# A change to a kernel

A Trainium2 kernel in raw Bass. Each change is traced through the code before it is run; then its result is given, and at the end why.

## The inputs

From the reference program:

~~~python
D_MODEL = 1024
BATCH = 1
SEQ = 256
DEPTH = 1
HEAD_DIM = 64
N_FOX_HEADS = D_MODEL // 128
N_DIFF_HEADS = D_MODEL // 256
DIFF_V_DIM = 2 * HEAD_DIM
FOX_WIDTH = N_FOX_HEADS * HEAD_DIM
DIFF_QK_WIDTH = N_DIFF_HEADS * 2 * HEAD_DIM
DIFF_WIDTH = N_DIFF_HEADS * DIFF_V_DIM
MIX_WIDTH = FOX_WIDTH + DIFF_WIDTH
FOX_Q0 = 0
FOX_K0 = FOX_Q0 + FOX_WIDTH
FOX_V0 = FOX_K0 + FOX_WIDTH
FOX_F0 = FOX_V0 + FOX_WIDTH
DIFF_Q0 = FOX_F0 + N_FOX_HEADS
DIFF_K0 = DIFF_Q0 + DIFF_QK_WIDTH
DIFF_V0 = DIFF_K0 + DIFF_QK_WIDTH
IN_WIDTH = DIFF_V0 + DIFF_WIDTH
BLOCK_Q = 128
NUM_BUCKETS = 32
MAX_DISTANCE = 128
N_EXPERTS = 32
TOP_K = 4
D_FF = D_MODEL
SWIGLU_ALPHA = 1.702
SWIGLU_LIMIT = 7.0
MOE_BLOCK = 256
PLE_DIM = 256
NORM_EPS = 1e-6
NEG_INF = -1e30
kernel_name = 'hybrid_fox_diffattn_moe_ple'
_drawn_inputs = setup_inputs
def setup_inputs(seed: int = 0) -> dict:
    key = jax.random.key(seed)
    ks = jax.random.split(key, 26)
    f32 = jnp.float32
    nrm = lambda k, shape, s: jax.random.normal(k, shape, f32) * s
    gain = lambda k, shape: 1.0 + 0.02 * jax.random.normal(k, shape, f32)
    return {
        'x': nrm(ks[0], (BATCH, SEQ, D_MODEL), 1.0),
        'p': nrm(ks[1], (DEPTH, BATCH, SEQ, PLE_DIM), 1.0),
        'rel_bias': nrm(ks[2], (NUM_BUCKETS, N_DIFF_HEADS), 0.3),
        'g_attn': gain(ks[3], (DEPTH, D_MODEL)),
        'w_in': nrm(ks[4], (DEPTH, D_MODEL, IN_WIDTH), D_MODEL ** -0.5),
        'b_f': 3.0 + 0.5 * jax.random.normal(ks[5], (DEPTH, N_FOX_HEADS), f32),
        'g_fox_q': gain(ks[6], (DEPTH, HEAD_DIM)),
        'g_fox_k': gain(ks[7], (DEPTH, HEAD_DIM)),
        'g_diff_q': gain(ks[8], (DEPTH, HEAD_DIM)),
        'g_diff_k': gain(ks[9], (DEPTH, HEAD_DIM)),
        'lambda_q1': nrm(ks[10], (DEPTH, HEAD_DIM), 0.1),
        'lambda_k1': nrm(ks[11], (DEPTH, HEAD_DIM), 0.1),
        'lambda_q2': nrm(ks[12], (DEPTH, HEAD_DIM), 0.1),
        'lambda_k2': nrm(ks[13], (DEPTH, HEAD_DIM), 0.1),
        'g_subln': gain(ks[14], (DEPTH, DIFF_V_DIM)),
        'w_out': nrm(ks[15], (DEPTH, MIX_WIDTH, D_MODEL), MIX_WIDTH ** -0.5),
        'g_mlp': gain(ks[16], (DEPTH, D_MODEL)),
        'w_router': nrm(ks[17], (DEPTH, D_MODEL, N_EXPERTS), D_MODEL ** -0.5),
        'b_router': nrm(ks[18], (DEPTH, N_EXPERTS), 0.01),
        'w1': nrm(ks[19], (DEPTH, N_EXPERTS, D_MODEL, 2 * D_FF), D_MODEL ** -0.5),
        'b1': nrm(ks[20], (DEPTH, N_EXPERTS, 2 * D_FF), 0.01),
        'w2': nrm(ks[21], (DEPTH, N_EXPERTS, D_FF, D_MODEL), D_FF ** -0.5),
        'b2': nrm(ks[22], (DEPTH, N_EXPERTS, D_MODEL), 0.01),
        'g_ple': gain(ks[23], (DEPTH, D_MODEL)),
        'w_ple_gate': nrm(ks[24], (DEPTH, D_MODEL, D_MODEL), D_MODEL ** -0.5),
        'w_ple_proj': nrm(ks[25], (DEPTH, PLE_DIM, D_MODEL), PLE_DIM ** -0.5),
    }
def setup_inputs(seed=0):
    import zlib
    import numpy as np
    out = dict(_drawn_inputs(seed))
    spreads = {}
    factors = {'g_fox_q': 5.014,
     'g_fox_k': 5.149,
     'lambda_q1': 6.816,
     'g_subln': 2.746,
     'b1': 8.0,
     'b2': 8.0,
     'g_ple': 200.0,
     'b_router': 2.892}
    for name, (base, spread) in spreads.items():
        noise = np.random.default_rng([zlib.crc32(name.encode()), seed]).standard_normal(out[name].shape)
        drawn = base * np.exp(spread * noise) if base else spread * noise
        out[name] = __import__('jax').numpy.asarray(drawn.astype(out[name].dtype))
    for name, factor in factors.items():
        out[name] = (out[name] * factor).astype(out[name].dtype)
    return out
~~~

## The kernel

This version passes the check below. Parts that the changes do not touch are left out, as marked.

~~~python
import numpy as np
import concourse.bass as bass
from concourse import mybir
from concourse.alu_op_type import AluOpType as ALU
from contextlib import ExitStack
F32 = mybir.dt.float32
I32 = mybir.dt.int32
U32 = mybir.dt.uint32
ACT = mybir.ActivationFunctionType
X = mybir.AxisListType.X
P = 128
T = 256
TT = T // P
D = 1024
KD = D // P
FOX_HEADS, DIFF_HEADS, HD, DV = 8, 4, 64, 128
AUG = HD + 2
FOX_F0 = 3 * FOX_HEADS * HD
GROUP = 512
GROUP_COL = [0, 512, 1024, FOX_F0 + 8, FOX_F0 + 520, FOX_F0 + 1032]
UNITS = 12
QK_UNITS = [0, 1, 2, 3, 6, 7, 8, 9]
V_UNITS = [4, 5, 10, 11]
EPS = 1e-6
NEG = -1e30
LAM_INIT = 0.8 - 0.6 * 1.0
ALPHA, LIMIT = 1.702, 7.0
BUCKETS, VROW = 32, 384
E = 32
TOPK = 4
SLOTS = 64
MORE = T // SLOTS - 1
EXTRA = T * TOPK // SLOTS
ITEMS = E + EXTRA
COLS = ITEMS + 2
RING = 12
CH = 2048
EARLY = 5
ORDER = ([("proj", 0), ("cum", 0)]
         + [s for u in range(1, 5) for s in (("proj", u), ("qkT", u - 1))]
         + [("proj", 5), ("sc", 0), ("sc", 1)]
         + [("proj", 6), ("pt", 0), ("pt", 1), ("sc", 2), ("sc", 3)]
         + [("proj", 7), ("qkT", 6), ("pv", 0), ("pv", 1), ("pt", 2), ("pt", 3), ("sc", 4), ("sc", 5)]
         + [("proj", 8), ("qkT", 7), ("pv", 2), ("pv", 3), ("pt", 4), ("pt", 5), ("sc", 6), ("sc", 7)]
# ... lines 45 to 50 left out
def spread(ap, axis, n):
    dims = [list(d) for d in ap.ap]
    dims.insert(axis, [0, n])
    return bass.AP(ap.tensor, ap.offset, dims)
class Turns:
    def __init__(self, eng, sem):
        self.eng, self.sem, self.n, self.base = eng, sem, 0, 0
    def step(self, ins):
        ins.then_inc(self.sem, 1)
        self.n += 1
    def link(self, ins):
        self.step(ins)
        self.eng.wait_ge(self.sem, self.base + self.n)
def build(nc, a, out):
    with ExitStack() as ctx:
        def sb(name, shape, dt=F32):
            return ctx.enter_context(nc.sbuf_tensor(name, shape, dt))
        def sem(name):
            return ctx.enter_context(nc.semaphore(name))
        ring = sb("ring", [P, RING, CH])
        wide = sb("wide", [P, KD, D])
        hres = sb("hres", [P, TT, D])
        xn = sb("xn", [P, TT, D])
        aT = sb("aT", [P, KD, T])
        junk = aT[:, :, :].rearrange("p k t -> p (k t)").rearrange("p (h n) -> p h n", h=TT)
# ... lines 76 to 88 left out
        ssq, rstd, mhalf = cut(TT), cut(TT), cut(8)
# ... lines 90 to 120 left out
        S = [at(10528, VROW), at(10912, VROW), at(0, VROW), at(VROW, VROW)]
        PT = [at(11296, VROW), at(11680, VROW)]
        sq = at(12064, GROUP)
        b1r, b2r = at(1056, 2 * D), at(3104, D)
        pin, pT = at(3104, TT, 256), at(3616, TT, T)
        hT = at(0, 4, P)
        o = [4128]
        def take(*shape):
            v = at(o[0], *shape)
            o[0] += int(np.prod(shape))
            return v
        wp = take(TT, D)
# ... lines 133 to 140 left out
        M = take(TT, E)
# ... lines 142 to 146 left out
        mid_junk = at(5152, TT, D)
        bcol = at(672, 1)
        lT = at(712, T)
        halfsum = dms
# ... lines 151 to 153 left out
        Y = [ctx.enter_context(nc.psum_tensor(f"sum{i}", [P, 512], F32)) for i in range(4)]
        H = ctx.enter_context(nc.psum_tensor("hidden", [P, 1024], F32))
        GB = ctx.enter_context(nc.psum_tensor("tokens", [P, 512], F32))
        TB = ctx.enter_context(nc.psum_tensor("outputs", [P, 512], F32))
        B = Y + [H[:, 0:512], H[:, 512:1024], GB, TB]
        skew = nc.dram_tensor("skew", (P, DIFF_HEADS * VROW), F32, kind="Internal").ap()
        names = """consts_made mhalf_made gain_ones gain_scaled masked_bucket vec_loaded head_loaded wf_loaded router_loaded
            gcols_T gcols_ready vrow_T vrow_ready skew_stored t5_loaded
            sums_ready mean_ready pow_done xn_ready xT_done xT_ready
            fT_done fT_copied f_done z_ready fe_ready logf_ready cum_done c_ready lam_ready lam_exp
            proj_done sq_ready qk_scaled v_copied qk_ready turned turned_copied
            sc_done sc_masked sc_max exp_done comb_ready pt_done pt_copied pv_done pv_taken dsum_ready
            mixT_done mixT_copied wout_loaded out_done res_ready
            logitsT_done lT_ready logits_done top_ready mask_ready gate_exp ranks_done ranks_taken extra_ready byexpert_T byexpert_ready offs_done
            items_ready tables_done tables_ready iotas_made b_loaded b_used
            b1_cleared gt_cleared chunk_used sel_ready sg_ready expert_ready gath_done gath_taken glu_ready sig_ready
            hid_ready hT_done hT_taken out_taken sgt_done sgt_taken comb_done
            gate_loaded tail_loaded y_taken pT_done pT_ready pp_done gate_done sigmoid_ready gated y_final stored
            dve_turn act_turn pool_turn""".split()
        s = {n: sem(n) for n in names}
        x_loaded = [sem(f"x_loaded{i}") for i in range(TT)]
        win_loaded = [sem(f"win_loaded{i}") for i in range(RING)]
        chunk_loaded = [sem(f"chunk_loaded{i}") for i in range(RING)]
        w_in = a["w_in"][0]
        w1, w2 = a["w1"][0], a["w2"][0]
        def rows(ap):
            return ap.rearrange("(k p) n -> p k n", p=P)
        def unit_free(eng, u):
            if u in QK_UNITS:
                eng.wait_ge(s["qk_scaled"], QK_UNITS.index(u) + 1)
            else:
                eng.wait_ge(s["v_copied"], V_UNITS.index(u) + 1)
        turned_after, n_turned = {}, 0
        for step, i in ORDER:
# ... lines 188 to 194 left out
        def buf(i):
            return i % 2 if i < 8 else i % 4
        def first_buf(job):
            return job % 2 if job < 8 else 2 * (job % 2)
        def first_sum(job):
            return job % 2 if job < 8 else 2 * (job - 8)
        TRB = B[4:6]
        early = [wide[:, 2 * c:2 * c + 2, :].rearrange("p k n -> p (k n)") for c in range(4)]
        early.append(aT[:, :, :].rearrange("p k t -> p (k t)"))
        block = ctx.enter_context(nc.Block())
        @block.sync
        def _(sp):
            x, pe_in = a["x"][0], a["p"][0, 0]
            for tt in range(TT):
                sp.dma_start(hres[:, tt, :], x[tt * P:(tt + 1) * P, :]).then_inc(x_loaded[tt], 16)
            for c in range(RING):
                g, half = c // 2, c % 2
                if c == 0:
                    sp.wait_ge(s["vec_loaded"], 16 * 5)
                if c == 2:
                    sp.wait_ge(s["wf_loaded"], 16 * 2)
                    sp.wait_ge(s["head_loaded"], 16 * 11)
                src = rows(w_in[half * 512:(half + 1) * 512, GROUP_COL[g]:GROUP_COL[g] + GROUP])
                sp.dma_start(ring[:, c, :].rearrange("p (k n) -> p k n", k=4), src).then_inc(win_loaded[c], 16)
            sp.dma_start(wide[:, :, :], rows(a["w_out"][0])).then_inc(s["wout_loaded"], 16)
            def load(e, c, dst):
                if c < KD:
# ... lines 222 to 226 left out
            def load_item(e, before, chunks=range(RING)):
                for c in chunks:
                    before(c)
                    load(e, c, ring[:, c, :])
# ... lines 231 to 242 left out
            sp.dma_start(wp, rows(a["w_ple_proj"][0])).then_inc(s["tail_loaded"], 16)
            sp.dma_start(pin, pe_in.rearrange("(t p) n -> p t n", p=P)).then_inc(s["tail_loaded"], 16)
            for c in range(EARLY):
                sp.wait_ge(chunk_loaded[c], 32)
                sp.wait_ge(s["chunk_used"], c + 1)
                load(2, c, ring[:, c, :])
            load_item(1, lambda c: sp.wait_ge(s["chunk_used"], c + 1), range(EARLY, RING))
            load_item(2, lambda c: sp.wait_ge(s["chunk_used"], RING + c + 1), range(EARLY, RING))
            with sp.Fori(3, E) as e:
                load_item(e, lambda c: sp.wait_ge(s["chunk_used"], (e - 1) * RING + (c + 1)))
            sp.wait_ge(s["tables_ready"], 1)
            n = sp.value_load(ints[0:1, EXTRA:EXTRA + 1], min_val=0, max_val=EXTRA)
            with sp.If(n > 0):
                with sp.Fori(0, (n + 1) // 2 * 2) as i:
                    e = sp.value_load(ints[0:1, bass.ds(i, 1)], min_val=0, max_val=E - 1)
                    load_item(e, lambda c: sp.wait_ge(s["chunk_used"], (i + (E - 1)) * RING + (c + 1)))
            sp.wait_ge(s["chunk_used"], RING + EARLY)
            sp.dma_start(wide[:, :, :], rows(a["w_ple_gate"][0])).then_inc(s["gate_loaded"], 16)
            for q in range(4):
                tt, half = q // 2, q % 2
                sp.wait_ge(s["y_final"], q + 1)
                sp.dma_start(out[0, tt * P:(tt + 1) * P, half * 512:(half + 1) * 512],
                             xn[:, tt, half * 512:(half + 1) * 512]).then_inc(s["stored"], 16)
            sp.wait_ge(s["stored"], 64)
        @block.gpsimd
        def _(pool):
            g = nc.gpsimd
            tn = Turns(pool, s["pool_turn"])
            g.memset(mhalf, -0.5).then_inc(s["mhalf_made"], 1)
            g.memset(ident[:, :], 0.0).then_inc(s["pool_turn"], 1)
            g.memset(ones[:, :], 1.0).then_inc(s["pool_turn"], 1)
            g.memset(fmask, 0.0).then_inc(s["pool_turn"], 1)
            tn.n = 3
            pool.wait_ge(s["pool_turn"], 3)
            g.affine_select(out=ident[:, :], in_=ident[:, :], compare_op=ALU.not_equal, fill=1.0, base=0,
                            pattern=[[-1, P]], channel_multiplier=1).then_inc(s["consts_made"], 1)
            g.affine_select(out=upper[:, :], in_=ones[:, :], compare_op=ALU.is_ge, fill=0.0, base=0,
                            pattern=[[1, P]], channel_multiplier=-1).then_inc(s["consts_made"], 1)
            g.affine_select(out=fmask[:, P:T], in_=fmask[:, P:T], compare_op=ALU.is_ge, fill=NEG, base=0,
                            pattern=[[-1, P]], channel_multiplier=1).then_inc(s["consts_made"], 1)
            pows = {"norm": [(ssq[:, tt:tt + 1], rstd[:, tt:tt + 1]) for tt in range(TT)],
                    "qk": [(ms, qr)], "sub": [(dms, dr)]}
            k = 0
            def power(src, dst):
                nonlocal k
                k += 1
                pool.wait_ge(s["mean_ready"], k)
                g.tensor_tensor(dst, src, mhalf[:, 0:src.shape[1]], ALU.pow).then_inc(s["pow_done"], 1)
            for pair in pows["norm"]:
                power(*pair)
            pool.wait_ge(s["vrow_ready"], 1)
            pool.dma_start(skew[:, :].rearrange("p (h n) -> h p n", h=DIFF_HEADS),
                           spread(vrow[0:DIFF_HEADS, :], 1, P)).then_inc(s["skew_stored"], 16)
            n = DIFF_HEADS * VROW
            back = bass.AP(skew.tensor, skew.offset + P - 1, [[n - 1, P], [VROW, DIFF_HEADS], [1, T]])
            for step, i in ORDER:
                if (step, i) == ("proj", 6):
                    pool.wait_ge(s["skew_stored"], 16)
                    pool.dma_start(t5, back).then_inc(s["t5_loaded"], 16)
                if step == "proj" and i in QK_UNITS:
                    power(*pows["qk"][0])
                if step == "pv" and i >= 8:
                    power(*pows["sub"][0])
            pool.wait_ge(s["pv_done"], 12)
            pool.wait_ge(s["sc_masked"], 16)
            g.iota(iota1, [[1, SLOTS]], base=1, channel_multiplier=0,
                   allow_small_or_imprecise_dtypes=True).then_inc(s["iotas_made"], 1)
            g.iota(iotae, [[1, E]], base=0, channel_multiplier=0,
                   allow_small_or_imprecise_dtypes=True).then_inc(s["iotas_made"], 1)
            g.iota(iota16, [[1, EXTRA]], base=0, channel_multiplier=0,
                   allow_small_or_imprecise_dtypes=True).then_inc(s["iotas_made"], 1)
            g.iota(iotap, [[0, 1]], base=0, channel_multiplier=1,
                   allow_small_or_imprecise_dtypes=True).then_inc(s["iotas_made"], 1)
            g.memset(arena[:, 1056:4128], 0.0).then_inc(s["b1_cleared"], 1)
            g.memset(GT, 0.0).then_inc(s["gt_cleared"], 1)
            g.memset(outs, 0.0).then_inc(s["out_taken"], 2)
            g.memset(SGT, 0.0).then_inc(s["sgt_taken"], 1)
            for pair in pows["norm"]:
                power(*pair)
            for pair in pows["norm"]:
                power(*pair)
        @block.scalar
        def _(act):
# ... lines 326 to 334 left out
            def sums(tt, scratch):
                c.activation(scratch[:, tt, :], hres[:, tt, :], ACT.Square,
                             accum_out=ssq[:, tt:tt + 1]).then_inc(s["sums_ready"], 1)
# ... lines 338 to 356 left out
            def tr_copy(j, dst, src, scale):
                act.wait_ge(s["turned"], j + 1)
                c.activation(dst, src, ACT.Copy if isinstance(scale, float) else ACT.Identity,
                             scale=scale).then_inc(s["turned_copied"], 1)
            act.wait_ge(s["gain_scaled"], 1)
            j = 0
            for step, i in ORDER:
# ... lines 364 to 390 left out
                elif step == "pt":
                    if i >= 2:
                        act.wait_ge(s["pv_done"], i - 1)
                    tr_copy(j, PT[i % 2], TRB[j % 2][:, 0:VROW], 1.0)
                    j += 1
                elif step == "pv" and i >= 8:
                    act.wait_ge(s["pv_done"], i + 1)
                    act.wait_ge(s["pow_done"], powers_before[step, i])
                    for b in range(TT):
                        ins = c.activation(sq[:, b * DV:(b + 1) * DV], B[6 + i % 2][:, b * DV:(b + 1) * DV],
                                           ACT.Square, scale=rsum[:, first_sum(i), b:b + 1], accum_out=dms[:, b:b + 1])
                        ins.then_inc(s["dsum_ready"], 1)
                elif step == "mix":
                    for tt in range(TT):
                        tr_copy(j, aT[:, 4 * i:4 * i + 4, tt * P:(tt + 1) * P],
                                TRB[j % 2][:, :].rearrange("p (h t) -> p h t", h=4), gsub if i else 1.0)
                        j += 1
            act.dma_start(bcol[0:E, :], a["b_router"].rearrange("a p -> p a")).then_inc(s["router_loaded"], 16)
            for tt in range(TT):
                for half, dst in enumerate((halfsum, ssq)):
                    act.wait_ge(s["res_ready"], 2 * tt + half + 1)
                    cols = slice(half * 512, (half + 1) * 512)
                    c.activation(mid_junk[:, tt, cols], hres[:, tt, cols], ACT.Square,
                                 accum_out=dst[:, tt:tt + 1]).then_inc(s["sums_ready"], 1)
            for tt in range(TT):
                act.wait_ge(s["top_ready"], tt + 1)
                c.activation(e4[:, tt, :], mx8[:, tt, 0:TOPK], ACT.Exp, bias=nv0[:, tt:tt + 1],
                             accum_out=es[:, tt:tt + 1]).then_inc(s["gate_exp"], 1)
            act.wait_ge(s["tables_ready"], 1)
            n = act.value_load(ints[0:1, EXTRA:EXTRA + 1], min_val=0, max_val=EXTRA)
            with act.Fori(0, (n + 1) // 2 + E // 2) as p:
                for i in range(2):
                    act.wait_ge(s["glu_ready"], 2 * p + (i + 1))
                    c.activation(sig, glu, ACT.Sigmoid, scale=ALPHA).then_inc(s["sig_ready"], 1)
                    if i == 0:
                        act.wait_ge(s["sgt_done"], p + 1)
                        c.copy(SGT.rearrange("p a t -> p (a t)"), GB[:, :]).then_inc(s["sgt_taken"], 1)
                    act.wait_ge(s["hT_done"], 2 * p + (i + 1))
                    c.copy(hT.rearrange("p k c -> p (k c)"), TB[:, :]).then_inc(s["hT_taken"], 1)
                    act.wait_ge(s["chunk_used"], 2 * RING * p + (i + 1) * RING)
                    c.copy(outs[0:SLOTS, i, :], TB[0:SLOTS, :])
                    c.copy(outs[SLOTS:P, 1 - i, :], TB[SLOTS:P, :]).then_inc(s["out_taken"], 1)
            for tt in range(TT):
                act.wait_ge(s["y_taken"], 2 * tt + 2)
                sums(tt, junk)
            for q in range(4):
                act.wait_ge(s["gate_done"], q + 1)
                c.activation(ring[:, q, 0:512], Y[q][:, :], ACT.Sigmoid).then_inc(s["sigmoid_ready"], 1)
        @block.tensor
        def _(pe):
            mm, tr = nc.tensor.matmul, nc.tensor.transpose
            pe.wait_ge(s["consts_made"], 2)
            pe.wait_ge(s["vec_loaded"], 16 * 5)
            tr(B[0][:, 0:3 * KD], grow[0:3 * KD, :], ident[0:3 * KD, 0:3 * KD]).then_inc(s["gcols_T"], 1)
            pe.wait_ge(s["masked_bucket"], 1)
            mm(B[7][0:DIFF_HEADS, 0:VROW], relb[0:BUCKETS + 1, :], bucket[0:BUCKETS + 1, :],
               start=True, stop=True).then_inc(s["vrow_T"], 1)
            def turn_x(k, tt, banks):
                pe.wait_ge(s["xn_ready"], TT * k + tt + 1)
                for b in range(2):
                    for m in range(4):
                        ins = tr(banks[2 * tt + b][:, m * P:(m + 1) * P],
                                 xn[:, tt, (4 * b + m) * P:(4 * b + m + 1) * P], ident[:, :])
                    ins.then_inc(s["xT_done"], 1)
            for tt in range(TT):
                turn_x(0, tt, B[2:6])
# ... lines 457 to 468 left out
            def bank_turn():
                if j >= 2:
                    pe.wait_ge(s["turned_copied"], j - 1)
                return TRB[j % 2]
# ... lines 473 to 578 left out
            def turn_logits(tt):
                pe.wait_ge(s["lT_ready"], tt + 1)
                tr(B[5][:, T + tt * E:T + (tt + 1) * E], lT[0:E, tt * P:(tt + 1) * P],
                   ident[0:E, 0:E]).then_inc(s["logits_done"], 1)
# ... lines 583 to 593 left out
            turn_logits(1)
            pe.wait_ge(s["mask_ready"], 1)
            mm(B[2][:, 0:E], upper[:, :], M[:, 0, :], start=True, stop=True)
            mm(B[2][:, E:2 * E], ones[:, :], M[:, 0, :], start=True, stop=False)
            mm(B[3][0:E, 0:1], M[:, 0, :], ones[:, 0:1], start=True, stop=False)
            pe.wait_ge(s["mask_ready"], 2)
            mm(B[2][:, E:2 * E], upper[:, :], M[:, 1, :], start=False, stop=True)
            mm(B[3][0:E, 0:1], M[:, 1, :], ones[:, 0:1], start=False, stop=True).then_inc(s["ranks_done"], 1)
            def gather(b):
                for k in range(4):
                    for tt in range(TT):
                        ins = mm(GB[:, k * P:(k + 1) * P], xn[:, tt, (4 * b + k) * P:(4 * b + k + 1) * P],
                                 Sel[:, tt, :], start=(k == 0 and tt == 0), stop=(tt == 1), skip_group_check=True)
                ins.then_inc(s["gath_done"], 1)
            def combine():
                for q in range(4):
                    tt, half = q // 2, q % 2
                    ins = mm(Y[q][:, :], SGT[:, half, tt * P:(tt + 1) * P], outs[:, half, :],
                             start=False, stop=False, skip_group_check=True)
                ins.then_inc(s["comb_done"], 1)
            pe.wait_ge(s["ranks_taken"], 1)
            for q, table in enumerate((P1i, Gi)):
                for tt in range(TT):
                    ins = tr(B[4][0:E, q * T + tt * P:q * T + (tt + 1) * P], table[:, tt, 0:E], ident[:, :])
            ins.then_inc(s["byexpert_T"], 1)
            pe.wait_ge(s["extra_ready"], 1)
            mm(B[5][0:E, 0:1], upper[0:E, 0:E], extra[0:E, :], start=True, stop=True)
            mm(B[5][0:1, 1:2], ones[0:E, 0:1], extra[0:E, :], start=True, stop=True).then_inc(s["offs_done"], 1)
            pe.wait_ge(s["sel_ready"], 1)
            gather(0)
            pe.wait_ge(s["b_loaded"], 32)
            pe.wait_ge(s["byexpert_ready"], 1)
            for q in range(4):
                tt, half = q // 2, q % 2
                ins = mm(Y[q][:, :], GT[:, tt * P:(tt + 1) * P], b2r[:, half * 512:(half + 1) * 512],
                         start=True, stop=False, skip_group_check=True)
            ins.then_inc(s["b_used"], 1)
            pe.wait_ge(s["items_ready"], 1)
            w = EXTRA + 2
# ... lines 633 to 645 left out
            def pair(p, first=False):
                def chunk(c, i):
                    return early[c] if first and i == 1 and c < EARLY else ring[:, c, :]
                for i in range(2):
                    if i == 0:
                        pe.wait_ge(s["expert_ready"], p + 1)
                    for g in range(2):
                        for u in range(2):
                            c0 = u * D + g * 512
                            mm(H[u * SLOTS:(u + 1) * SLOTS, g * 512:(g + 1) * 512],
                               expert1[:, i * SLOTS:(i + 1) * SLOTS], b1r[:, c0:c0 + 512], start=True, stop=False)
                    for k in range(KD):
                        if i == 0 and k % 4 == 0:
                            pe.wait_ge(s["gath_taken"], 2 * p + (k // 4 + 1))
                        pe.wait_ge(chunk_loaded[k], (2 * p + (i + 1)) * 16)
                        for g in range(2):
                            for u in range(2):
                                c0 = u * D + g * 512
                                ins = mm(H[u * SLOTS:(u + 1) * SLOTS, g * 512:(g + 1) * 512],
                                         xsel[:, k, i * SLOTS:(i + 1) * SLOTS], chunk(k, i)[:, c0:c0 + 512],
                                         start=False, stop=(k == KD - 1))
                        ins.then_inc(s["chunk_used"], 1)
                    if i == 0:
                        pe.wait_ge(s["out_taken"], 2 * p + 2)
                        pe.wait_ge(s["sgt_taken"], p + 1)
                        combine()
                        pe.wait_ge(s["sg_ready"], p + 1)
                        for v in range(2):
                            for tt in range(TT):
                                ins = tr(GB[:, (2 * v + tt) * P:(2 * v + tt + 1) * P],
                                         SG[:, tt, v * SLOTS:v * SLOTS + P], ident[:, :])
                        ins.then_inc(s["sgt_done"], 1)
                    else:
                        pe.wait_ge(s["sel_ready"], p + 2)
                        pe.wait_ge(s["sgt_taken"], p + 2)
                        gather(0)
                    pe.wait_ge(s["hid_ready"], 2 * p + (i + 1))
                    if i:
                        pe.wait_ge(s["out_taken"], 2 * p + 3)
                    for k in range(4):
                        ins = tr(TB[:, k * P:(k + 1) * P], prod[:, k * P:(k + 1) * P], ident[:, :])
                    ins.then_inc(s["hT_done"], 1)
                    if i:
                        pe.wait_ge(s["gath_taken"], 2 * p + 3)
                        gather(1)
                    pe.wait_ge(s["hT_taken"], 2 * p + (i + 1))
                    for k in range(KD):
                        c = KD + k // 2
                        if k % 2 == 0:
                            pe.wait_ge(chunk_loaded[c], (2 * p + (i + 1)) * 16)
                        for u in range(2):
                            c0 = (k % 2) * D + (u ^ i) * 512
                            ins = mm(TB[u * SLOTS:(u + 1) * SLOTS, :],
                                     hT[:, k % 4, (k // 4) * SLOTS:(k // 4 + 1) * SLOTS], chunk(c, i)[:, c0:c0 + 512],
                                     start=(k == 0), stop=(k == KD - 1))
                        if k % 2:
                            ins.then_inc(s["chunk_used"], 1)
            pair(0, first=True)
            with pe.Fori(1, pairs) as p:
                pair(p)
            pe.wait_ge(s["tail_loaded"], 32)
            pe.wait_ge(s["gath_taken"], pairs * 2 + 2)
            for k in range(2):
                for tt in range(TT):
                    ins = tr(GB[:, k * T + tt * P:k * T + (tt + 1) * P], pin[:, tt, k * P:(k + 1) * P], ident[:, :])
            ins.then_inc(s["pT_done"], 1)
            pe.wait_ge(s["out_taken"], pairs * 2 + 2)
            pe.wait_ge(s["sgt_taken"], pairs + 1)
            combine()
            pe.wait_ge(s["pT_ready"], 1)
            for q in range(4):
                tt, half = q // 2, q % 2
                for k in range(2):
                    ins = mm(B[4 + q][:, :], pT[:, k, tt * P:(tt + 1) * P], wp[:, k, half * 512:(half + 1) * 512],
                             start=(k == 0), stop=(k == 1))
            ins.then_inc(s["pp_done"], 1)
            for tt in range(TT):
                turn_x(2, tt, Y)
            pe.wait_ge(s["gate_loaded"], 16)
            for q in range(4):
                tt, half = q // 2, q % 2
                pe.wait_ge(s["xT_ready"], 8 + max(q + 1, 2 * tt + 2))
                for k in range(KD):
                    ins = mm(Y[q][:, :], aT[:, k, tt * P:(tt + 1) * P], wide[:, k, half * 512:(half + 1) * 512],
                             start=(k == 0), stop=(k == KD - 1))
                ins.then_inc(s["gate_done"], 1)
        @block.vector
        def _(dve):
            v = nc.vector
            tn = Turns(dve, s["dve_turn"])
            v.memset(gains, 1.0).then_inc(s["gain_ones"], 1)
            v.memset(relb[BUCKETS:BUCKETS + 1, :], NEG).then_inc(s["masked_bucket"], 1)
            n_pow = 0
            def request(ins):
                nonlocal n_pow
                n_pow += 1
                ins.then_inc(s["mean_ready"], 1)
            def mean(dst, src, n):
                request(v.tensor_scalar(dst, src, 1.0 / n, EPS, ALU.mult, ALU.add))
            def norm_mean(k, tt):
                sq_sum = ssq[:, tt:tt + 1]
                if k == 1:
                    dve.wait_ge(s["sums_ready"], TT + 2 * tt + 1)
                    part = halfsum[:, tt:tt + 1]
                    tn.link(v.tensor_scalar(part, part, 1.0 / D, EPS, ALU.mult, ALU.add))
                    dve.wait_ge(s["sums_ready"], TT + 2 * tt + 2)
                    request(v.scalar_tensor_tensor(out=sq_sum, in0=sq_sum, scalar=1.0 / D, in1=part,
                                                   op0=ALU.mult, op1=ALU.add))
                else:
                    dve.wait_ge(s["sums_ready"], (3 * TT if k else 0) + tt + 1)
                    mean(sq_sum, sq_sum, D)
            def norm_rows(k, tt):
                dve.wait_ge(s["pow_done"], n_pow)
                v.tensor_scalar(xn[:, tt, :], hres[:, tt, :], rstd[:, tt:tt + 1], None,
                                ALU.mult).then_inc(s["xn_ready"], 1)
            def norm_cols(k, tt, banks):
                for b in range(2):
                    dve.wait_ge(s["xT_done"], 4 * k + 2 * tt + b + 1)
                    v.tensor_tensor(aT[:, 4 * b:4 * b + 4, tt * P:(tt + 1) * P],
                                    banks[2 * tt + b][:, :].rearrange("p (k t) -> p k t", k=4),
                                    spread(gcols[:, KD * k + 4 * b:KD * k + 4 * b + 4], 2, P),
                                    ALU.mult).then_inc(s["xT_ready"], 1)
            def head_constants():
                dve.wait_ge(s["head_loaded"], 16 * 11)
                tn.link(v.tensor_tensor(lamp, lamv[:, 0:4:2, :], lamv[:, 1:4:2, :], ALU.mult))
                v.tensor_reduce(lam[:, 0:2], lamp, X, ALU.add).then_inc(s["lam_ready"], 1)
                v.tensor_scalar(gq66[0:HD], gq66[0:HD], HD ** -0.5, None, ALU.mult)
                v.tensor_scalar(gq2, gq2, HD ** -0.5, None, ALU.mult)
                v.tensor_scalar(gsub, gsub, 1.0 - LAM_INIT, None, ALU.mult).then_inc(s["gain_scaled"], 1)
# ... lines 775 to 778 left out
            v.tensor_copy(gcols[:, :], B[0][:, 0:3 * KD]).then_inc(s["gcols_ready"], 1)
# ... lines 780 to 783 left out
            v.tensor_copy(fT[0:8, :], B[6][0:8, 0:T]).then_inc(s["fT_copied"], 1)
# ... lines 785 to 789 left out
            v.tensor_tensor(zn, z, zn, ALU.min).then_inc(s["z_ready"], 1)
# ... lines 791 to 796 left out
            v.tensor_tensor(logf, zlow, ze, ALU.subtract).then_inc(s["logf_ready"], 1)
# ... lines 798 to 838 left out
                    v.tensor_tensor(w[:, P:VROW], bank[:, P:VROW], bias, ALU.add).then_inc(s["sc_masked"], 1)
# ... lines 840 to 878 left out
                v.tensor_tensor(h, B[q][:, :], h, ALU.add).then_inc(s["res_ready"], 1)
# ... lines 880 to 889 left out
                v.tensor_scalar(nv0[:, tt:tt + 1], m8[:, 0:1], -1.0, None, ALU.mult).then_inc(s["top_ready"], 1)
# ... lines 891 to 895 left out
                v.tensor_reduce(M[:, tt, :], o4.rearrange("p j e -> p e j"), X, ALU.add).then_inc(s["mask_ready"], 1)
# ... lines 897 to 926 left out
            def of_pair(table, i):
                cols = table[:, :, bass.ds(i, 2)]
                return spread(cols, 3, SLOTS)
            def four(t, n):
                return t[:, :, 0:n * SLOTS].rearrange("p t (i c) -> p t i c", i=n)
            def select(i):
                v.tensor_tensor(four(Sel, 2), spread(spread(iota1, 1, 2), 1, TT), of_pair(P1i, i),
                                ALU.is_equal).then_inc(s["sel_ready"], 1)
# ... lines 935 to 938 left out
            def bias_of(i):
                v.tensor_copy(expert1.rearrange("p (i c) -> p i c", i=2),
                              spread(Eall[:, bass.ds(i, 2)], 2, SLOTS)).then_inc(s["expert_ready"], 1)
            def take_tokens(b):
                v.tensor_tensor(xsel[:, 4 * b:4 * b + 4, :], GB[:, :].rearrange("p (k c) -> p k c", k=4),
                                spread(gcols[:, KD + 4 * b:KD + 4 * b + 4], 2, P),
                                ALU.mult).then_inc(s["gath_taken"], 1)
# ... lines 946 to 949 left out
            v.tensor_reduce(extra[0:E], over[0:E], X, ALU.add).then_inc(s["extra_ready"], 1)
# ... lines 951 to 954 left out
            v.tensor_copy(arena[0:E, 0:2 * T], B[4][0:E, :]).then_inc(s["byexpert_ready"], 1)
# ... lines 956 to 968 left out
            for r in range(MORE):
# ... lines 970 to 972 left out
                if r < MORE - 1:
                    tn.link(ins)
            ins.then_inc(s["items_ready"], 1)
            weigh(0)
            bias_of(0)
            dve.wait_ge(s["gath_done"], 1)
            take_tokens(0)
            dve.wait_ge(s["tables_done"], 1)
            w = EXTRA + 2
            v.tensor_copy(P1i[:, :, E:COLS], TB[:, 0:TT * w].rearrange("p (t i) -> p t i", t=TT))
            v.tensor_copy(Gi[:, :, E:COLS], TB[:, TT * w:2 * TT * w].rearrange("p (t i) -> p t i", t=TT))
            v.tensor_copy(ints[0:1, 0:EXTRA], TB[0:1, 4 * w:4 * w + EXTRA]).then_inc(s["tables_ready"], 1)
            dve.wait_ge(s["gath_done"], 2)
            take_tokens(1)
            dve.wait_ge(s["tables_ready"], 1)
            n = dve.value_load(ints[0:1, EXTRA:EXTRA + 1], min_val=0, max_val=EXTRA)
            pairs = (n + 1) // 2 + E // 2
            before, per = tn.n, 4
            with dve.Fori(0, pairs) as p:
                tn.base, tn.n = p * per + before, 0
                for i in range(2):
                    dve.wait_ge(s["chunk_used"], 2 * RING * p + (i * RING + KD))
                    v.tensor_scalar(glu, H[:, 0:1024:2], LIMIT, None, ALU.min).then_inc(s["glu_ready"], 1)
                    tn.link(v.tensor_scalar(lin, H[:, 1:1024:2], -LIMIT, LIMIT, ALU.max, ALU.min))
                    tn.link(v.scalar_tensor_tensor(out=lin, in0=lin, scalar=1.0, in1=glu, op0=ALU.add,
                                                   op1=ALU.mult))
                    dve.wait_ge(s["sig_ready"], 2 * p + (i + 1))
                    v.tensor_tensor(prod, lin, sig, ALU.mult).then_inc(s["hid_ready"], 1)
                    if i == 0:
                        select(2 * p + 2)
                        dve.wait_ge(s["sel_ready"], p + 2)
                        dve.wait_ge(s["sgt_done"], p + 1)
                        weigh(2 * p + 2)
                    else:
                        bias_of(2 * p + 2)
                        for b in range(2):
                            dve.wait_ge(s["gath_done"], 2 * p + (b + 3))
                            take_tokens(b)
                assert tn.n == per
            dve.wait_ge(s["pT_done"], 1)
            v.tensor_copy(pT, GB[:, :].rearrange("p (k t) -> p k t", k=2)).then_inc(s["pT_ready"], 1)
            dve.wait_ge(s["comb_done"], pairs + 1)
            for q in range(4):
                tt, half = q // 2, q % 2
                h = hres[:, tt, half * 512:(half + 1) * 512]
                v.tensor_tensor(h, Y[q][:, :], h, ALU.add).then_inc(s["y_taken"], 1)
            for tt in range(TT):
                norm_mean(2, tt)
                norm_rows(2, tt)
            for tt in range(TT):
                norm_cols(2, tt, Y)
            dve.wait_ge(s["pp_done"], 1)
            for q in range(4):
                tt, half = q // 2, q % 2
                g = ring[:, q, 0:512]
                dve.wait_ge(s["sigmoid_ready"], q + 1)
                v.tensor_tensor(g, B[4 + q][:, :], g, ALU.mult).then_inc(s["gated"], 1)
                dve.wait_ge(s["gated"], q + 1)
                v.tensor_tensor(xn[:, tt, half * 512:(half + 1) * 512], g,
                                hres[:, tt, half * 512:(half + 1) * 512], ALU.add).then_inc(s["y_final"], 1)
INPUTS = ["x", "p", "rel_bias", "g_attn", "w_in", "b_f", "g_fox_q", "g_fox_k", "g_diff_q", "g_diff_k",
          "lambda_q1", "lambda_k1", "lambda_q2", "lambda_k2", "g_subln", "w_out", "g_mlp", "w_router", "b_router",
          "w1", "b1", "w2", "b2", "g_ple", "w_ple_gate", "w_ple_proj"]
def bucket_table():
    table = np.zeros((BUCKETS + 1, VROW), np.float32)
    exact = BUCKETS // 2
# ... lines 1039 to 1048 left out
def kernel(**inputs):
# ... lines 1050 to 1055 left out
    for name, v in named.items():
        arrays[f"in_{name}"] = v
        args[name] = nc.dram_tensor(f"in_{name}", v.shape, mybir.dt.from_np(v.dtype), kind="ExternalInput").ap()
    out = nc.dram_tensor("out_dram", (1, T, D), F32, kind="ExternalOutput").ap()
# ... lines 1060 to 1062 left out
~~~

## The check

Each version is built for the chip and then run in the instruction-level simulator with its race detector on. The run must end, and the outputs must be finite and agree with the reference within bounds. A version can fail by a data race, a semaphore race, a deadlock, NaN or inf, wrong values, a read of memory that it has not written, or a refusal by the build. The simulator fills memory that was never written with NaN and refuses most reads of bytes that still belong to an earlier tile. The race detector takes semaphore waits and drains, with what follows from them, as order. Queue order serves between TensorE's matmuls and transposes, except in the row-tile case below; on another engine it does not order a compute instruction's write after an earlier compute instruction's read, whatever the distance. It also counts as data races, when nothing orders them, two engines on one PSUM bank and 32-partition quadrant, reads included; two matmuls from different row tiles of one tiling mode into one bank and quadrant; and two Pool instructions in which different Q7 cores both read or both write the same 16 partitions, the cores being counted from each operand's start partition. A wait on an engine's compute instruction covers its earlier compute instructions. Most reads of SBUF or PSUM bytes last written under another tensor's name are refused, padding included.

## Change 1, to the kernel above

~~~diff
--- before.py
+++ after.py
@@ -35,6 +35,8 @@
 COLS = ITEMS + 2
 RING = 12
 CH = 2048
+PLE_PAIR = 8
+PARTS = [(0, 0, 512), (0, 512, 512), (1, 0, 512), (1, 512, 256), (1, 768, 256)]
 EARLY = 5
 ORDER = ([("proj", 0), ("cum", 0)]
          + [s for u in range(1, 5) for s in (("proj", u), ("qkT", u - 1))]
@@ -167,8 +169,8 @@
             logitsT_done lT_ready logits_done top_ready mask_ready gate_exp ranks_done ranks_taken extra_ready byexpert_T byexpert_ready offs_done
             items_ready tables_done tables_ready iotas_made b_loaded b_used
             b1_cleared gt_cleared chunk_used sel_ready sg_ready expert_ready gath_done gath_taken glu_ready sig_ready
-            hid_ready hT_done hT_taken out_taken sgt_done sgt_taken comb_done
-            gate_loaded tail_loaded y_taken pT_done pT_ready pp_done gate_done sigmoid_ready gated y_final stored
+            hid_ready hT_done hT_taken out_taken sgt_done sgt_taken y_done
+            gate_loaded tail_loaded y_taken pT_done pT_ready pp_done pp_taken ple_ready gate_done sigmoid_ready gated y_final stored
             dve_turn act_turn pool_turn""".split()
         s = {n: sem(n) for n in names}
         x_loaded = [sem(f"x_loaded{i}") for i in range(TT)]
@@ -199,6 +201,8 @@
         def first_sum(job):
             return job % 2 if job < 8 else 2 * (job - 8)
         TRB = B[4:6]
+        def gate_bank(tt, c0, n):
+            return B[4 + 2 * tt + c0 // 512][:, c0 % 512:c0 % 512 + n]
         early = [wide[:, 2 * c:2 * c + 2, :].rearrange("p k n -> p (k n)") for c in range(4)]
         early.append(aT[:, :, :].rearrange("p k t -> p (k t)"))
         block = ctx.enter_context(nc.Block())
@@ -258,12 +262,10 @@
                     load_item(e, lambda c: sp.wait_ge(s["chunk_used"], (i + (E - 1)) * RING + (c + 1)))
             sp.wait_ge(s["chunk_used"], RING + EARLY)
             sp.dma_start(wide[:, :, :], rows(a["w_ple_gate"][0])).then_inc(s["gate_loaded"], 16)
-            for q in range(4):
-                tt, half = q // 2, q % 2
+            for q, (tt, c0, n) in enumerate(PARTS):
                 sp.wait_ge(s["y_final"], q + 1)
-                sp.dma_start(out[0, tt * P:(tt + 1) * P, half * 512:(half + 1) * 512],
-                             xn[:, tt, half * 512:(half + 1) * 512]).then_inc(s["stored"], 16)
-            sp.wait_ge(s["stored"], 64)
+                sp.dma_start(out[0, tt * P:(tt + 1) * P, c0:c0 + n], xn[:, tt, c0:c0 + n]).then_inc(s["stored"], 16)
+            sp.wait_ge(s["stored"], 16 * len(PARTS))
         @block.gpsimd
         def _(pool):
             g = nc.gpsimd
@@ -406,12 +408,14 @@
                                 TRB[j % 2][:, :].rearrange("p (h t) -> p h t", h=4), gsub if i else 1.0)
                         j += 1
             act.dma_start(bcol[0:E, :], a["b_router"].rearrange("a p -> p a")).then_inc(s["router_loaded"], 16)
-            for tt in range(TT):
-                for half, dst in enumerate((halfsum, ssq)):
-                    act.wait_ge(s["res_ready"], 2 * tt + half + 1)
-                    cols = slice(half * 512, (half + 1) * 512)
-                    c.activation(mid_junk[:, tt, cols], hres[:, tt, cols], ACT.Square,
-                                 accum_out=dst[:, tt:tt + 1]).then_inc(s["sums_ready"], 1)
+            def half_sums(ready, scratch):
+                for tt in range(TT):
+                    for half, dst in enumerate((halfsum, ssq)):
+                        act.wait_ge(s[ready], 2 * tt + half + 1)
+                        cols = slice(half * 512, (half + 1) * 512)
+                        c.activation(scratch[:, tt, cols], hres[:, tt, cols], ACT.Square,
+                                     accum_out=dst[:, tt:tt + 1]).then_inc(s["sums_ready"], 1)
+            half_sums("res_ready", mid_junk)
             for tt in range(TT):
                 act.wait_ge(s["top_ready"], tt + 1)
                 c.activation(e4[:, tt, :], mx8[:, tt, 0:TOPK], ACT.Exp, bias=nv0[:, tt:tt + 1],
@@ -430,12 +434,10 @@
                     act.wait_ge(s["chunk_used"], 2 * RING * p + (i + 1) * RING)
                     c.copy(outs[0:SLOTS, i, :], TB[0:SLOTS, :])
                     c.copy(outs[SLOTS:P, 1 - i, :], TB[SLOTS:P, :]).then_inc(s["out_taken"], 1)
-            for tt in range(TT):
-                act.wait_ge(s["y_taken"], 2 * tt + 2)
-                sums(tt, junk)
-            for q in range(4):
+            half_sums("y_taken", ring[:, 5:7, 0:D])
+            for q, (tt, c0, n) in enumerate(PARTS):
                 act.wait_ge(s["gate_done"], q + 1)
-                c.activation(ring[:, q, 0:512], Y[q][:, :], ACT.Sigmoid).then_inc(s["sigmoid_ready"], 1)
+                c.activation(ring[:, q, 0:n], gate_bank(tt, c0, n), ACT.Sigmoid).then_inc(s["sigmoid_ready"], 1)
         @block.tensor
         def _(pe):
             mm, tr = nc.tensor.matmul, nc.tensor.transpose
@@ -605,12 +607,13 @@
                         ins = mm(GB[:, k * P:(k + 1) * P], xn[:, tt, (4 * b + k) * P:(4 * b + k + 1) * P],
                                  Sel[:, tt, :], start=(k == 0 and tt == 0), stop=(tt == 1), skip_group_check=True)
                 ins.then_inc(s["gath_done"], 1)
-            def combine():
+            def combine(last=False):
                 for q in range(4):
                     tt, half = q // 2, q % 2
                     ins = mm(Y[q][:, :], SGT[:, half, tt * P:(tt + 1) * P], outs[:, half, :],
                              start=False, stop=False, skip_group_check=True)
-                ins.then_inc(s["comb_done"], 1)
+                    if last:
+                        ins.then_inc(s["y_done"], 1)
             pe.wait_ge(s["ranks_taken"], 1)
             for q, table in enumerate((P1i, Gi)):
                 for tt in range(TT):
@@ -701,32 +704,39 @@
                         if k % 2:
                             ins.then_inc(s["chunk_used"], 1)
             pair(0, first=True)
-            with pe.Fori(1, pairs) as p:
+            with pe.Fori(1, PLE_PAIR + 1) as p:
                 pair(p)
             pe.wait_ge(s["tail_loaded"], 32)
-            pe.wait_ge(s["gath_taken"], pairs * 2 + 2)
+            pe.wait_ge(s["gath_taken"], PLE_PAIR * 2 + 4)
             for k in range(2):
                 for tt in range(TT):
                     ins = tr(GB[:, k * T + tt * P:k * T + (tt + 1) * P], pin[:, tt, k * P:(k + 1) * P], ident[:, :])
             ins.then_inc(s["pT_done"], 1)
-            pe.wait_ge(s["out_taken"], pairs * 2 + 2)
-            pe.wait_ge(s["sgt_taken"], pairs + 1)
-            combine()
             pe.wait_ge(s["pT_ready"], 1)
             for q in range(4):
                 tt, half = q // 2, q % 2
+                if q >= 2:
+                    pe.wait_ge(s["pp_taken"], q - 1)
                 for k in range(2):
-                    ins = mm(B[4 + q][:, :], pT[:, k, tt * P:(tt + 1) * P], wp[:, k, half * 512:(half + 1) * 512],
-                             start=(k == 0), stop=(k == 1))
-            ins.then_inc(s["pp_done"], 1)
-            for tt in range(TT):
-                turn_x(2, tt, Y)
+                    ins = mm(B[4 + half][:, :], pT[:, k, tt * P:(tt + 1) * P],
+                             wp[:, k, half * 512:(half + 1) * 512], start=(k == 0), stop=(k == 1))
+                ins.then_inc(s["pp_done"], 1)
+            pe.wait_ge(s["pp_taken"], 4)
+            with pe.Fori(PLE_PAIR + 1, pairs) as p:
+                pair(p)
+            pe.wait_ge(s["out_taken"], pairs * 2 + 2)
+            pe.wait_ge(s["sgt_taken"], pairs + 1)
+            combine(last=True)
+            pe.wait_ge(s["gath_taken"], pairs * 2 + 2)
+            turn_x(2, 0, Y)
             pe.wait_ge(s["gate_loaded"], 16)
-            for q in range(4):
-                tt, half = q // 2, q % 2
-                pe.wait_ge(s["xT_ready"], 8 + max(q + 1, 2 * tt + 2))
+            for q, (tt, c0, n) in enumerate(PARTS):
+                if q == 1:
+                    turn_x(2, 1, Y)
                 for k in range(KD):
-                    ins = mm(Y[q][:, :], aT[:, k, tt * P:(tt + 1) * P], wide[:, k, half * 512:(half + 1) * 512],
+                    if k % 4 == 0:
+                        pe.wait_ge(s["xT_ready"], 8 + 2 * tt + k // 4 + 1)
+                    ins = mm(gate_bank(tt, c0, n), aT[:, k, tt * P:(tt + 1) * P], wide[:, k, c0:c0 + n],
                              start=(k == 0), stop=(k == KD - 1))
                 ins.then_inc(s["gate_done"], 1)
         @block.vector
@@ -744,15 +754,16 @@
                 request(v.tensor_scalar(dst, src, 1.0 / n, EPS, ALU.mult, ALU.add))
             def norm_mean(k, tt):
                 sq_sum = ssq[:, tt:tt + 1]
-                if k == 1:
-                    dve.wait_ge(s["sums_ready"], TT + 2 * tt + 1)
+                if k:
+                    before = (2 * k - 1) * TT + 2 * tt
+                    dve.wait_ge(s["sums_ready"], before + 1)
                     part = halfsum[:, tt:tt + 1]
                     tn.link(v.tensor_scalar(part, part, 1.0 / D, EPS, ALU.mult, ALU.add))
-                    dve.wait_ge(s["sums_ready"], TT + 2 * tt + 2)
+                    dve.wait_ge(s["sums_ready"], before + 2)
                     request(v.scalar_tensor_tensor(out=sq_sum, in0=sq_sum, scalar=1.0 / D, in1=part,
                                                    op0=ALU.mult, op1=ALU.add))
                 else:
-                    dve.wait_ge(s["sums_ready"], (3 * TT if k else 0) + tt + 1)
+                    dve.wait_ge(s["sums_ready"], tt + 1)
                     mean(sq_sum, sq_sum, D)
             def norm_rows(k, tt):
                 dve.wait_ge(s["pow_done"], n_pow)
@@ -988,7 +999,7 @@
             n = dve.value_load(ints[0:1, EXTRA:EXTRA + 1], min_val=0, max_val=EXTRA)
             pairs = (n + 1) // 2 + E // 2
             before, per = tn.n, 4
-            with dve.Fori(0, pairs) as p:
+            def pair(p):
                 tn.base, tn.n = p * per + before, 0
                 for i in range(2):
                     dve.wait_ge(s["chunk_used"], 2 * RING * p + (i * RING + KD))
@@ -1009,27 +1020,41 @@
                             dve.wait_ge(s["gath_done"], 2 * p + (b + 3))
                             take_tokens(b)
                 assert tn.n == per
+            with dve.Fori(0, PLE_PAIR + 1) as p:
+                pair(p)
             dve.wait_ge(s["pT_done"], 1)
             v.tensor_copy(pT, GB[:, :].rearrange("p (k t) -> p k t", k=2)).then_inc(s["pT_ready"], 1)
-            dve.wait_ge(s["comb_done"], pairs + 1)
+            aside = junk[:, 0, :]
             for q in range(4):
                 tt, half = q // 2, q % 2
+                dst = wp[:, 1, :] if tt else aside
+                dve.wait_ge(s["pp_done"], 4 if tt else q + 1)
+                v.tensor_copy(dst[:, half * 512:(half + 1) * 512], B[4 + half][:, :]).then_inc(s["pp_taken"], 1)
+            dve.wait_ge(s["pp_taken"], 2)
+            v.tensor_copy(wp[:, 0, :], aside).then_inc(s["ple_ready"], 1)
+            with dve.Fori(PLE_PAIR + 1, pairs) as p:
+                pair(p)
+            def add_experts(q):
+                tt, half = q // 2, q % 2
                 h = hres[:, tt, half * 512:(half + 1) * 512]
+                dve.wait_ge(s["y_done"], q + 1)
                 v.tensor_tensor(h, Y[q][:, :], h, ALU.add).then_inc(s["y_taken"], 1)
-            for tt in range(TT):
-                norm_mean(2, tt)
-                norm_rows(2, tt)
+            for q in range(3):
+                add_experts(q)
+            norm_mean(2, 0)
+            add_experts(3)
+            norm_rows(2, 0)
+            norm_mean(2, 1)
+            norm_rows(2, 1)
             for tt in range(TT):
                 norm_cols(2, tt, Y)
-            dve.wait_ge(s["pp_done"], 1)
-            for q in range(4):
-                tt, half = q // 2, q % 2
-                g = ring[:, q, 0:512]
+            dve.wait_ge(s["ple_ready"], 1)
+            for q, (tt, c0, n) in enumerate(PARTS):
+                g = ring[:, q, 0:n]
                 dve.wait_ge(s["sigmoid_ready"], q + 1)
-                v.tensor_tensor(g, B[4 + q][:, :], g, ALU.mult).then_inc(s["gated"], 1)
+                v.tensor_tensor(g, wp[:, tt, c0:c0 + n], g, ALU.mult).then_inc(s["gated"], 1)
                 dve.wait_ge(s["gated"], q + 1)
-                v.tensor_tensor(xn[:, tt, half * 512:(half + 1) * 512], g,
-                                hres[:, tt, half * 512:(half + 1) * 512], ALU.add).then_inc(s["y_final"], 1)
+                v.tensor_tensor(xn[:, tt, c0:c0 + n], g, hres[:, tt, c0:c0 + n], ALU.add).then_inc(s["y_final"], 1)
 INPUTS = ["x", "p", "rel_bias", "g_attn", "w_in", "b_f", "g_fox_q", "g_fox_k", "g_diff_q", "g_diff_k",
           "lambda_q1", "lambda_k1", "lambda_q2", "lambda_k2", "g_subln", "w_out", "g_mlp", "w_router", "b_router",
           "w1", "b1", "w2", "b2", "g_ple", "w_ple_gate", "w_ple_proj"]
~~~

### Trace

1. The hunks, in order.
- Constants: `PLE_PAIR = 8`, and `PARTS` with five output pieces, the last two 256 columns wide.
- Semaphores: `comb_done` goes; `y_done`, `pp_taken` and `ple_ready` come.
- `gate_bank` maps a piece onto `B[4..7]`, which are the two H halves, GB and TB.
- SP stores five pieces, with `stored` to 80.
- ACT: `half_sums` is made a function and reused with scratch `ring[:, 5:7, 0:D]`; there are five sigmoids reading `gate_bank`.
- PE: `combine(last)`; the pair loop splits after pair 8, with the PLE projection between on GB, `B[4]` and `B[5]`; the gate matmuls go to `gate_bank`, and `turn_x(2, 1, Y)` sits after piece 0.
- DVE: `norm_mean(2, ...)` takes the two-half path; the loop splits; the projection is evacuated into `aside` (aT) and `wp`; `add_experts` and the tail are reordered.

2. Loop split on PE and DVE. PE runs pair 0, then 1..8, then 9..pairs-1. DVE runs 0..8, then 9..pairs-1. Since `pairs = (n + 1) // 2 + 16`, it is at least 16, so the second loops make at least 7 trips. SP and ACT keep absolute counts in their own loops, and no count inside `pair` changes. The split agrees on both sides.

3. Is GB free for the `pin` transposes? `gath_taken` is 2 before pair 0 and gains 2 per pair, so it is 2 + 18 = 20 after pair 8. PE waits for `PLE_PAIR * 2 + 4` = 20. ACT's GB copy of pair 8 is behind `sgt_taken >= p + 2`, waited for before `gather(0)`. DVE then reads GB into `pT` after `pT_done`, and PE waits for `pT_ready` before going on. GB is closed.

4. Are `B[4]` and `B[5]` free mid-loop? DVE's H reads of pair 8, i = 1 precede `hid_ready` 18, which PE waited for. By hand:
- q=0 writes B[4], `pp_done` 1. q=1 writes B[5], `pp_done` 2.
- q=2 needs `pp_taken` 1, meaning B[4] has been copied. q=3 needs `pp_taken` 2.
- DVE copies q=0 at 1 and q=1 at 2, then q=2 and q=3 at `pp_done` 4.

While DVE reads B[5] for q=1, PE may write B[4], another bank. Pair 9 starts only behind `pe.wait_ge(s["pp_taken"], 4)`. No bank is shared here.

5. `wp` is both matmul operand and destination. `wp[:, 1, :]` is overwritten after `pp_done >= 4`, after all eight projection matmuls. `wp[:, 0, :]` is written later still, and `dve.wait_ge(s["pp_taken"], 2)` covers both writes of `aside`. The source `aside` is aT, whose last earlier reader is PE's early chunk 4 in pair 0; DVE has waited on later `chunk_used` values. Later `norm_cols` rewrites aT after the DVE read of `aside`; the `tn.link` waits in pairs 9 and later cover that read. `pin` and `wp` arrive by `tail_loaded` 32; the SP waits ahead of those DMAs are left out, but the DMAs did not move. The arena ranges are pin 3104..3616, pT 3616..4128 and wp 4128..6176, which are disjoint.

6. Final combination. `out_taken >= pairs * 2 + 2` and `sgt_taken >= pairs + 1` match one increment per half pair and per pair plus the initial 2 and 1. `y_done` rises per q, so DVE reads Y[q] while PE writes Y[q+1], separate banks. The removed `comb_done` has no remaining printed waiter. `xn` is rewritten by `norm_rows(2, 0)` after `y_done`, which covers the last gathers on PE. Scratch `ring[:, 5:7]` is written after `y_taken`, hence after PE's last chunk read. The sigmoid destinations are ring slots 0..4, clear of slots 5 and 6.

7. Sum counts. `sums_ready` holds 2 + 4 = 6 before the tail. For k=2 `before` is 6 and 8, giving waits 7, 8 and 9, 10; four activations bring it to 10. For k=1 it is 2 and 4, as before. `halfsum` and `ssq` are rewritten by ACT behind `y_taken`, after DVE's and Pool's older uses.

8. `tn.link` in `norm_mean(2, ...)` now runs outside the loop, with `tn.base = p * per + before` left from the last `pair(p)` and `tn.n` going from 4 to 5. Does the target agree? The true total after the link is before + 4·pairs + 1. With p = pairs - 1 the target is before + 4(pairs - 1) + 5, the same number. With p = pairs it would be 4 too high and DVE would stop. The printed lines do not show what `p` holds after `Fori` exits, and the Trainium skill does not say. This stays an open deadlock risk.

9. Transposes and gate waits. `turn_x(2, 0, Y)` waits for `xn_ready` 5 and writes Y[0], Y[1], both already read by `add_experts`. `turn_x(2, 1, Y)` waits for 6 and writes Y[2], Y[3], read before `norm_rows(2, 0)`. `xT_ready` waits are 9, 10 for tt=0 and 11, 12 for tt=1, matching `norm_cols`. PE has `gath_taken` for GB and `out_taken` for TB before the gate matmuls, so first use of all four banks is safe.

10. Gate banks piece by piece, from `B[4 + 2 * tt + c0 // 512][:, c0 % 512:...]`:
- q=0 (0,0,512): B[4].
- q=1 (0,512,512): B[5].
- q=2 (1,0,512): B[6], GB.
- q=3 (1,512,256): B[7], TB columns 0..255.
- q=4 (1,768,256): B[7], TB columns 256..511.

Pieces 3 and 4 share one 2 KiB bank on all four quadrants. Does anything keep ACT's read of piece 3 away from PE's writes of piece 4? ACT runs `act.wait_ge(s["gate_done"], q + 1)`, so at `gate_done` 4 it reads TB[:, 0:256]. PE, after the increment for piece 3, goes straight into eight matmuls writing TB[:, 256:512]. Its only waits in that iteration are `xT_ready` 11 and 12, already met for q=2. There is no PE wait on `sigmoid_ready`, and ACT does not wait for `gate_done` 5 before its fourth activation. The two accesses are unordered.

11. Do disjoint columns excuse that pair? The Trainium skill's PSUM page says a TensorE write with a ScalarE read on one bank and quadrant collides even at disjoint columns, and must be guarded by bank and quadrant. The check counts it too. The old code gave each gate quarter a bank of its own (`Y[q]`). The `start=True` of piece 4 clears only bits, so piece 3's finished data stay. The fault is the collision itself.

12. Remaining tail. DVE reads `wp[:, tt, ...]` after `ple_ready`, and `g` after `sigmoid_ready`. `xn` is overwritten only after the gate of that piece, which followed the transposes on PE. SP's five stores match `y_final` 1..5, and `stored` reaches 80. Nothing further appears.

13. Weighing. The TB collision between gate piece 4 on PE and the sigmoid of piece 3 on ACT follows from printed lines for any schedule, since no wait joins them. The stale `p` in step 8 would stop the run earlier, but only under loop-exit behaviour that is not shown. The forecast is a data race on PSUM bank `B[7]`, with a deadlock at the first tail `tn.link` as the second possibility.

Verdict before the run: it fails with a data race (chance of passing: 6 in 100).

### Result

The version failed with a data race.

~~~text
PsumBankConflict: PSUM bank conflict (core 0): Activation READ(outputs) and the earlier PE WRITE(outputs) both use PSUM bank 7, partitions 0-31, and nothing orders them: the earlier instruction is PE instruction #2655 and engine Activation is only synchronized with PE instructions through #2647.
Prior Instruction I-2014 :  PE Matmult out=[dt.float32@outputs_set+256:[[512, 128], [1, 256]]] in=[dt.float32@wide_set+7936:[[8192, 128], [1, 256]], dt.float32@aT_set+1920:[[2048, 128], [1, 128]]] start_tensor_calc=False stop_tensor_calc=True tile_size=(128, 128) tile_position=(0, 0)  update:S[gate_done]++1
Current Instruction I-754 : ACT Activation wait:S[gate_done]>=4 out=[dt.float32@ring_set+6144:[[24576, 128], [1, 256]]] in=[dt.float32@outputs_set:[[512, 128], [1, 256]], 0, 1, 0] func=ActivationFunctionType.Sigmoid  update:S[sigmoid_ready]++1
~~~

## Trying a fix

Steps 10 and 11 found this: PE #2655 writes `outputs_set+256` for the piece `(1, 768, 256)`, while the `Activation`, synchronized only through #2647 by `gate_done` >= 4, reads `outputs_set`, both in bank 7. The last piece needs a drained bank of its own; `Y[0]`, which is `B[0]`, is one.

~~~diff
--- before.py
+++ after.py
@@ -203,5 +203,6 @@
         TRB = B[4:6]
         def gate_bank(tt, c0, n):
-            return B[4 + 2 * tt + c0 // 512][:, c0 % 512:c0 % 512 + n]
+            bank = 0 if c0 == 768 else 4 + 2 * tt + c0 // 512
+            return B[bank][:, c0 % 512:c0 % 512 + n]
         early = [wide[:, 2 * c:2 * c + 2, :].rearrange("p k n -> p (k n)") for c in range(4)]
         early.append(aT[:, :, :].rearrange("p k t -> p (k t)"))
~~~

The matmuls and the sigmoid both take their bank from `gate_bank`, so piece 4 moves to `B[0]` on both sides. DVE's last read of `Y[0]` ends with `xT_ready` 9 or 10, which PE waited for in piece 0. No count changes. PE had already reached piece 4, so the tail links of step 8 did not stop the run. The remaining risk is a fault in the final gating or stores, where the trace's counts agree. Chance of passing: 92 in 100.

The patched version passed the check.

The run confirms that the move to `B[0]` clears the conflict with no new one; the patched version was not run on a chip. It cures the fault, adds no wait and gives up nothing of the change: piece 4 may still overlap the sigmoid of piece 3. "needs a drained bank of its own" is too strong: a PE wait for `sigmoid_ready` 4 before piece 4 would also mend it, at the cost of that overlap. "`xT_ready` 9 or 10" is exactly 9 for `Y[0]`.

## Why change 1 failed

Two engines on one PSUM bank and quadrant need an order, whichever columns they touch; the check's text states this. Before the change each gate quarter had a `Y[q]` of its own, so PE could go on while ACT read the finished one.

A chip would be harmed too when the two overlap: the Trainium skill's PSUM page measured an error and wrong read data for TensorE write against ScalarE read, disjoint columns included.

The trace in hindsight. The forecast was right, and steps 10 and 11 decided it. Step 8 left open what `p` holds after `Fori`, which depends on the builder and not on the printed lines. The failing run settles that it did not hang there: `gate_done` 4 needs `xT_ready` 12, which follows both tail `tn.link` waits. The patched version then ran to the end. Step 5 rested partly on left-out SP waits before the `wp` and `pin` loads; the passing run raised nothing there.

To carry over. When a change cuts output into smaller pieces, map every piece to its PSUM bank, and where two share one bank and quadrant, look for an order, in either direction, between the other engine's read of the first and TensorE's write of the second; separate columns do not protect.
